# A change to a kernel

A Trainium2 kernel in Tile. Each change is traced through the code before it is run; then its result is given, and at the end why.

## The inputs

From the reference program:

~~~python
D_MODEL = 1024
BATCH = 1
SEQ = 1024
DEPTH = 2
DEC_BATCH = 1
DEC_SEQ = 64
PAST_LEN = 128
CHUNK = 64
N_EVEN = (DEPTH + 1) // 2
N_ODD = DEPTH // 2
A_WIDTH = D_MODEL // 2
A_HEAD_DIM = 64
A_HEADS = A_WIDTH // A_HEAD_DIM
A_DECAY_LORA = 64
A_ICL_LORA = 64
A_GATE_LORA = 128
A_PROJ = 3 * A_WIDTH + A_DECAY_LORA + A_ICL_LORA + A_GATE_LORA
A_NORM_EPS = 64e-5
B_VWIDTH = D_MODEL // 2
B_KWIDTH = B_VWIDTH // 2
B_HEADS = 4
B_KEY_DIM = B_KWIDTH // B_HEADS
B_VAL_DIM = B_VWIDTH // B_HEADS
B_GATE_LORA = 16
B_GATE_NORM = 16.0
B_PROJ = 2 * B_KWIDTH + 2 * B_VWIDTH + B_GATE_LORA
MIX_PROJ = A_PROJ + B_PROJ
C_HEAD_DIM = 64
C_HEADS = D_MODEL // C_HEAD_DIM
C_PAST_CHUNKS = 8
C_PAST_ROWS = C_PAST_CHUNKS * CHUNK
C_BAND = C_PAST_ROWS + CHUNK
C_REL_CLIP = 128
FFN_HIDDEN = ((8 * D_MODEL + 3 * 256 - 1) // (3 * 256)) * 256
LN_EPS = 1e-5
DEEPNORM_ALPHA = (2.0 * DEPTH) ** 0.25
DEEPNORM_BETA = (8.0 * DEPTH) ** -0.25
NEG_INF = -1e30
F32 = jnp.float32
~~~

The reference program's inputs, by name, type and shape:

~~~text
x_prompt: float32 [1, 1024, 1024]
x_sample: float32 [1, 64, 1024]
state_a_wkv: float32 [1, 1, 8, 64, 64]
state_a_shift: float32 [1, 1, 1792]
state_b_gla: float32 [1, 1, 4, 64, 128]
cache_c_k: float32 [1, 1, 16, 128, 64]
cache_c_v: float32 [1, 1, 16, 128, 64]
w_in_mix: float32 [1, 1024, 3344]
a_mu: float32 [1, 1792]
a_w0: float32 [1, 512]
a_w2: float32 [1, 64, 512]
a_a0: float32 [1, 512]
a_a2: float32 [1, 64, 512]
a_g2: float32 [1, 128, 512]
a_k_k: float32 [1, 512]
a_k_a: float32 [1, 512]
a_r_k: float32 [1, 8, 64]
a_ln_w: float32 [1, 512]
a_ln_b: float32 [1, 512]
b_alpha_up: float32 [1, 16, 256]
b_alpha_bias: float32 [1, 256]
b_norm_w: float32 [1, 128]
w_out_mix: float32 [1, 1024, 1024]
c_w_qkv: float32 [1, 1024, 3072]
c_rel_bias: float32 [1, 16, 257]
c_w_o: float32 [1, 1024, 1024]
ln1_w: float32 [2, 1024]
ln1_b: float32 [2, 1024]
ln2_w: float32 [2, 1024]
ln2_b: float32 [2, 1024]
ffn_w_in: float32 [2, 1024, 5632]
ffn_w_out: float32 [2, 2816, 1024]
~~~

## The kernel

This version passes the check below. Parts that the changes do not touch are left out, as marked.

~~~python
from contextlib import ExitStack
from types import SimpleNamespace
import numpy as np
import concourse.bass as bass
import concourse.tile as tile
from concourse import mybir
F32 = mybir.dt.float32
F32R = mybir.dt.float32r
U8 = mybir.dt.uint8
AF = mybir.ActivationFunctionType
ALU = mybir.AluOpType
PS = bass.MemoryType.PSUM
DR = bass.MemoryType.DRAM
D = 1024
# ... lines 15 to 68 left out
class Kern:
# ... lines 70 to 76 left out
    def load_w(self, src, shape):
        nc = self.nc
        raw = self.wp.tile(shape, F32, tag="wr", name="wr", bufs=2)
        self.last_w = nc.sync.dma_start(raw, src).ins
        hi = self.wp.tile(shape, F32R, tag="wh", name="wh", bufs=self.WB)
        lo = self.wp.tile(shape, F32R, tag="wl", name="wl", bufs=self.WB)
# ... lines 83 to 104 left out
    def gemm_ts(self, ps, ws, hi, lo, kts, cols):
        n = len(kts)
        for i, kt in enumerate(kts):
# ... lines 108 to 110 left out
            self.T.matmul(ps, xh, wl, start=False, stop=(lo is None and i == n - 1))
            if lo is not None:
# ... lines 113 to 122 left out
    def setup(self):
        nc, tc, ctx = self.nc, self.tc, self.ctx
        self.WB = 4
# ... lines 126 to 130 left out
        self.wp = ctx.enter_context(tc.tile_pool(name="wp", bufs=2))
# ... lines 132 to 148 left out
        self.NSL, self.slot = 4, 0
# ... lines 150 to 170 left out
    def load_xt(self, hf, src=None, kts=range(8), cols=None, pool=None):
        x, cs = self.xt[hf], cols or slice(0, self.N[hf])
        n = cs.stop - cs.start
        for kt in kts:
            raw = pool.tile([128, n], F32, tag="yr", name="yraw", bufs=8) if pool else self.wp.tile([128, n], F32, tag="wr", name="xraw", bufs=2)
            self.nc.sync.dma_start(raw, self.a[f"xt{hf}"][:, kt, cs] if src is None else src[kt, :, cs])
# ... lines 177 to 242 left out
    def inproj_rwkv(self, hf, pool, w0={}):
        nc, V, A, G, T = self.nc, self.V, self.A, self.G, self.T
        n, c0 = self.N[hf], self.base[hf]
        for ct in (4, 5, 6, 7, 12, 13, 0, 8, 1, 9, 2, 10, 3, 11):
# ... lines 247 to 250 left out
            if ct < 12:
                which, p = ct // 4, ct % 4
                nc.sync.dma_start(self.rkv_d[which, p, :, c0 : c0 + n], xs)
                if which == 1:
# ... lines 255 to 267 left out
            elif ct == 12:
# ... lines 269 to 453 left out
    def rw2(self, sp, u):
# ... lines 455 to 472 left out
        t0 = sp.tile([128, n, 128], F32, tag="t0", name="t0", bufs=1)
# ... lines 474 to 479 left out
        nc.sync.dma_start(t0, self.mats(self.t_d[sl], n))
        u.btt = sp.tile([128, n, 2, 64], F32, tag="btt", name="btt", bufs=3)
        ttt = u.btt[:, :, 0, :]
        for h in range(2):
            A.copy(ttt[QH[h]], t0[QH[h], :, QH[h]])
# ... lines 485 to 491 left out
        for l in range(2):
# ... lines 493 to 496 left out
            if l == 0:
                A.copy(ys, pY)
                for c in range(n):
                    T.matmul(pZ[:, c, :], t0[:, c, :], ys[:, c, :], start=True, stop=True)
# ... lines 501 to 506 left out
    def state(self, sp, p, src=None):
        s = sp.tile([64, 2, 64], F32, tag=f"S{p}", name="S", bufs=2)
        if src is None:
# ... lines 510 to 516 left out
        def st(tag, w, bufs=2, rows=128):
# ... lines 518 to 538 left out
        bs, mv, rstd = st("bs", 12)[:W], st("mv", 4)[:W], st("rstd", 2)[:W]
        u.on = on = st("on", 128)[:W]
# ... lines 541 to 556 left out
        py = self.sbank("py")
# ... lines 558 to 563 left out
    def rwkv(self, hf, sp, n, src, S):
# ... lines 565 to 574 left out
        def three(i):
# ... lines 576 to 580 left out
            elif hf == 0 and c0 == PA - 64 * n:
# ... lines 582 to 651 left out
            G.tensor_tensor(rstd, rstd, self.mhalf, op=ALU.pow)
            A.mul(on, on, rstd)
            ps = self.sbank("gpy")
            T.transpose(ps[:, 256:384], on, self.ident)
            y = sp.tile([128, 2, 64], F32, tag="gy", name="gy", bufs=2)
            V.scalar_tensor_tensor(y, ps[:, 256:384].rearrange("p (h s) -> p h s", h=2), self.gnwh, sg[:, :, cs],
                                   op0=ALU.mult, op1=ALU.mult)
            nc.sync.dma_start(self.yg_d[4 + 2 * p : 6 + 2 * p, :, y0 + 64 * c : y0 + 64 * c + 64].rearrange("k p t -> p k t"), y)
        return S
    def gla(self, hf, sp, n, S):
        nc = self.nc
        def tile(p):
            return sp.tile([128, 128], F32, tag=f"gS{p}", name="gS", bufs=2)
        if S is None:
            S = [None, None]
            for p in range(2):
                s = tile(p)
                nc.sync.dma_start(s, self.a["gla0"][p])
                s = self.gla_unit(sp, p, 1, self.base[0] + SMP, s, SMP)
                nc.sync.dma_start(self.a["s_gla"][p], s)
                S[p] = tile(p)
                self.G.memset(S[p], 0.0)
                yield
        for c in range(0, (PA, NB)[hf] // 64, n):
            for p in range(2):
                S[p] = self.gla_unit(sp, p, n, self.base[hf] + 64 * c, S[p], 64 * c)
                yield
        if hf == 0:
            for p in range(2):
                nc.sync.dma_start(self.gla_d[p], S[p])
    def toks(self, hf):
        n = self.N[hf]
        t = [(i, 128 * i, min(128, n - 128 * i)) for i in range((n + 127) // 128)]
        return [t[i] for i in (2, 0, 3, 1, 4)] if self.paired and hf else t
    def load_acc(self, hf, src, pool):
        acc = {}
        for i, t0, m in self.toks(hf):
            acc[i] = pool.tile([128, D], F32, tag="acc", name="acc", bufs=len(self.toks(hf)))
            self.nc.sync.dma_start(acc[i][:m], src[self.base[hf] + t0 : self.base[hf] + t0 + m, :])
        return acc
    def tsg(self, hf, acc, wsrc, pairs, hi, lo, first, after=None, packed=None, between=None):
        def load(nh):
            ws = []
            for pr in pairs:
                h_, l_ = self.load_w(wsrc(nh, pr), [128, 2, 512])
                ws += [(h_[:, j, :], l_[:, j, :]) for j in range(2)]
            return ws
        kts = [2 * pr + j for pr in pairs for j in range(2)]
        def part(ws, nh, i, t0, m):
            two = packed and m == 64
            ps = self.bank()
            if two:
                self.gemm_ts(ps, ws, packed, None, kts, lambda x: x[:, 0:128])
            else:
                self.gemm_ts(ps[:m], ws, hi, lo, kts, lambda x: x[:, t0 : t0 + m])
            a = acc[i][:m, 512 * nh : 512 * nh + 512]
            if first:
                self.V.scalar_tensor_tensor(a, a, ALPHA, ps[:m], op0=ALU.mult, op1=ALU.add)
            else:
                self.V.tensor_tensor(a, a, ps[:m], op=ALU.add)
            if two:
                self.V.tensor_tensor(a, a, ps[m:], op=ALU.add)
        if after is None or between:
            for nh in range(2):
                ws = load(nh)
                for i, t0, m in self.toks(hf):
# ... lines 718 to 724 stand in the diff
            for i, t0, m in self.toks(hf):
                for nh in range(2):
                    part(ws[nh], nh, i, t0, m)
                after(i)
    def pack(self, pool):
        xt = self.xt[0]
        xs = pool.tile([128, 8, 128], F32R, tag="xpk", name="xpk", bufs=1)
        self.A.copy(xs[:, :, 0:64], xt.hi[:, :, SMP:])
        self.G.tensor_copy(xs[:, :, 64:128], xt.lo[:, :, SMP:])
        return lambda kt: xs[:, kt, :]
    def proj(self, hf, acc, wname, after, pool=None, between=None):
        xt = self.xt[hf]
# ... lines 737 to 743 stand in the diff
            self.nc.sync.dma_start(gb[:, j, :], bass.AP(tensor=src.tensor, offset=src.offset + layer * D, ap=[[0, 128], [1, D]]))
        V, A, G, T = self.V, self.A, self.G, self.T
        xt = self.xt[hf]
        def tile(i):
            t0 = 128 * i
            m = min(128, self.N[hf] - t0)
            a = acc[i][:m]
            halves = []
            bs = self.ap.tile([128, 2, 6], F32, tag="bs", name="bs", bufs=2)[:m]
            for j in range(2):
                V.bn_stats(bs[:, j, :], a[:, 512 * j : 512 * j + 512])
            mv = self.ap.tile([128, 2], F32, tag="mv", name="mv", bufs=2)[:m]
            V.bn_aggr(mv, bs)
            rstd = self.ap.tile([128, 1], F32, tag="rstd", name="rstd", bufs=2)[:m]
            G.tensor_scalar(rstd, mv[:, 1:2], 1.0, 1e-5, op0=ALU.mult, op1=ALU.add)
            G.tensor_tensor(rstd, rstd, self.mhalf[:m], op=ALU.pow)
            for j in range(2):
                c = slice(512 * j, 512 * j + 512)
                V.scalar_tensor_tensor(a[:, c], a[:, c], mv[:, 0:1], gb[:m, 0, c], op0=ALU.subtract, op1=ALU.mult)
                if j == 0:
                    A.mul(a[:, c], a[:, c], rstd)
                    G.tensor_tensor(a[:, c], a[:, c], gb[:m, 1, c], op=ALU.add)
                else:
                    V.scalar_tensor_tensor(a[:, c], a[:, c], rstd, gb[:m, 1, c], op0=ALU.mult, op1=ALU.add)
                if transpose:
                    ps = self.tpsum()
                    for k in range(4):
                        kt = 4 * j + k
                        T.transpose(ps[:, m * k : m * k + m], a[:, 128 * kt : 128 * kt + 128], self.ident[:m, :m])
                    p3 = ps[:, : 4 * m].rearrange("p (k t) -> p k t", k=4)
                    ks, ts = slice(4 * j, 4 * j + 4), slice(t0, t0 + m)
                    if sums is None:
                        self.split(xt.hi[:, ks, ts], xt.lo[:, ks, ts], p3)
                    else:
# ... lines 778 to 784 stand in the diff
    def ffn(self, hf, layer, acc, hp, after, last=None):
        n, xt, V, A = self.N[hf], self.xt[hf], self.V, self.A
        hs = {}
        done = 0
        for j in range(NHT):
            wg = self.load_w(self.a["w_fi"][layer, j], [128, 8, 128])
            wu = self.load_w(self.a["w_fi"][layer, NHT + j], [128, 8, 128])
            sg = self.banks(hf)
            self.gemm_ws(wg, xt, sg)
            t = hp.tile([128, n], F32, tag="ht", name="ht", bufs=2)
            for ps, c0, w in sg:
                A.activation(t[:, c0 : c0 + w], ps, AF.Tanh, scale=0.5)
                V.scalar_tensor_tensor(t[:, c0 : c0 + w], t[:, c0 : c0 + w], 1.0, ps, op0=ALU.add, op1=ALU.mult)
            su = self.banks(hf)
            self.gemm_ws(wu, xt, su)
            for ps, c0, w in su:
                V.scalar_tensor_tensor(t[:, c0 : c0 + w], t[:, c0 : c0 + w], 0.5, ps, op0=ALU.mult, op1=ALU.mult)
            hh = hp.tile([128, SMP + 128 if hf == 0 else n], F32R, tag="hh", name="hh", bufs=self.HB)
            hl = hp.tile([128, SMP if hf == 0 else n], F32R, tag="hl", name="hl", bufs=self.HB)
            A.copy(hh[:, :n], t)
            m = hl.shape[1]
            V.tensor_tensor(hl, t[:, :m], hh[:, :m].bitcast(F32), op=ALU.subtract)
            if hf == 0:
                V.tensor_tensor(hh[:, n : n + 64], t[:, m:n], hh[:, m:n].bitcast(F32), op=ALU.subtract)
            hs[j] = (hh, hl)
            end = j + 1
            if end in self.GROUPS:
                self.tsg(hf, acc, lambda nh, pr: self.a["w_fo"][layer, nh, pr], range(done // 2, end // 2),
                         lambda kt: hs[kt][0], lambda kt: hs[kt][1], done == 0, after() if end == NHT else None,
                         (lambda kt: hs[kt][0][:, SMP : SMP + 128]) if hf == 0 else None, last)
                for i in range(done, end):
                    del hs[i]
                done = end
            yield j
    def s_operands(self, pool, tmp):
        V, A = self.V, self.A
        hi, lo = self.xt[1].hi, self.xt[1].lo
        H = slice(0, 320), slice(320, 640)
        K = slice(0, 4), slice(4, 8)
        x = {"A11": [(t[:, K[0], H[0]]) for t in (hi, lo)], "A12": [(t[:, K[1], H[0]]) for t in (hi, lo)],
             "A22": [(t[:, K[1], H[1]]) for t in (hi, lo)], "S1": [(t[:, K[0], H[1]]) for t in (hi, lo)]}
        for n in ("S2", "S3", "S4"):
            x[n] = [pool.tile([128, 4, 320], F32R, name=n + p, tag=n + p) for p in "hl"]
        held = set()
        def put(n, cs, src, eng=None):
            self.split(x[n][0][:, :, cs], x[n][1][:, :, cs], src, eng)
        def chunk(q, p):
            cs = slice(64 * (q % 5), 64 * (q % 5) + 64)
            own, other = (("A11", "A12"), ("S1", "A22"))[:: 1 if q < 5 else -1]
            here = (q + 5) % 10 in held
            for n, src in zip(own, p):
                if n != "S1" or not here:
                    put(n, cs, src)
            if not here:
                held.add(q)
                return
            def tmp_(n):
                return tmp.tile([128, 4, 64], F32, tag=n, name=n, bufs=1)
            def back(n, t):
                V.tensor_tensor(t, x[n][0][:, :, cs].bitcast(F32), x[n][1][:, :, cs].bitcast(F32), op=ALU.add)
                return t
            c, s, t = tmp_("sc"), tmp_("ss"), tmp_("st")
            u, v = tmp_("su"), s
            if q < 5:
                a11, a12 = p
                back("S1", c)
                V.tensor_tensor(s, c, back("A22", t), op=ALU.add)
            else:
                a11, a12 = back("A11", t), None
                A.copy(c, p[0])
                V.tensor_tensor(s, p[1], c, op=ALU.add)
            put("S1", cs, s, self.G)
            V.tensor_tensor(c, a11, c, op=ALU.subtract)
            put("S3", cs, c, self.G)
            V.tensor_tensor(u, s, a11, op=ALU.subtract)
            put("S2", cs, u, self.G)
            V.tensor_tensor(v, a12 or back("A12", t), u, op=ALU.subtract)
            put("S4", cs, v, self.G)
        def sums(i, p1, p2):
            for e in range(2):
                chunk(2 * i + e, [p[:, :, 64 * e : 64 * e + 64] for p in (p1, p2)])
        return x, sums
    def s_weights(self, j, layer, turn):
        V, A, G, nc = self.V, self.A, self.G, self.nc
# ... lines 869 to 875 stand in the diff
            hi, lo = turn("wh", F32R)[:, :m], turn("wl", F32R)[:, :m]
            A.copy(hi, src)
            V.tensor_tensor(lo, src, hi.bitcast(F32), op=ALU.subtract)
            for i, n in enumerate(names):
                B[n] = hi[:, 4 * i : 4 * i + 4], lo[:, 4 * i : 4 * i + 4]
        put(("B11", "B21"), g)
        G.tensor_tensor(g[:, b1], u[:, b1], g[:, b1], op=ALU.subtract)
        G.tensor_tensor(u[:, b1], u[:, b2], u[:, b1], op=ALU.subtract)
        put(("B22",), u[:, b2])
        G.tensor_tensor(u[:, b2], u[:, b2], g[:, b1], op=ALU.subtract)
        put(("T3", "T2"), u)
# ... lines 887 to 897 stand in the diff
                for kt in range(4):
                    T.matmul(ps, wh[:, kt, :], xh[:, kt, :], start=(first and kt == 0), stop=False, skip_group_check=True)
                    T.matmul(ps, wh[:, kt, :], xl[:, kt, :], start=False, stop=False, skip_group_check=True)
                    T.matmul(ps, wl[:, kt, :], xh[:, kt, :], start=False, stop=(kt == 3), skip_group_check=True)
            def tmp(n, w=320):
                return hp.tile([128, w], F32, tag=n, name=n, bufs=2)
            t = tmp("ht", 640)
            t1, t2 = t[:, :320], t[:, 320:]
            c1, c2, c3 = tmp("c1"), tmp("c2"), tmp("c3")
            product(pa, "A11", "B11", True)
            A.copy(c1, pa)
            product(pc, "S1", "T1", True)
            product(pb, "S2", "T2", True)
            V.tensor_tensor(c1, pb, c1, op=ALU.add)
            V.tensor_tensor(c2, pc, c1, op=ALU.add)
            product(pd, "S3", "T3", True)
            V.tensor_tensor(c3, pd, c2, op=ALU.add)
            product(pe, "S4", "B22", True)
            V.tensor_tensor(c2, pe, c2, op=ALU.add)
            product(pa, "A12", "B21", False)
            A.activation(t1, pa, AF.Tanh, scale=0.5)
            V.scalar_tensor_tensor(t1, t1, 1.0, pa, op0=ALU.add, op1=ALU.mult)
            G.tensor_tensor(t1, t1, c2, op=ALU.mult)
            product(pd, "A22", "T4", False)
            V.tensor_tensor(c1, pd, c1, op=ALU.add)
            A.activation(t2, c1, AF.Tanh, scale=0.5)
            V.scalar_tensor_tensor(t2, t2, 1.0, c1, op0=ALU.add, op1=ALU.mult)
            G.tensor_tensor(t2, t2, c3, op=ALU.mult)
            hh, hl = hidden(j)
            A.activation(hh, t, AF.Copy, scale=0.5)
            V.scalar_tensor_tensor(hl, t, 0.5, hh.bitcast(F32), op0=ALU.mult, op1=ALU.subtract)
            hs[j] = hh, hl
            end = j + 1
            if end in self.GROUPS:
                self.tsg(1, acc, lambda nh, pr: self.a["w_fo"][layer, nh, pr], range(done // 2, end // 2),
                         lambda kt: hs[kt][0], lambda kt: hs[kt][1], done == 0, after() if end == NHT else None)
                for i in range(done, end):
                    del hs[i]
                done = end
    def bias_setup(self, pool):
        nc = self.nc
        r = pool.tile([128, NA], F32, tag="ht", name="r", bufs=2)[0:16, 0:384]
        nc.sync.dma_start(r[:, 127:384], self.a["rel_flip"])
        self.V.tensor_copy(r[:, 0:127], r[:, 127:128].to_broadcast([16, 127]))
        nc.sync.dma_start(self.brow_d, r)
    def bias_copies(self, h):
        self.nc.sync.dma_start(self.bias_d[h], self.brow_d[h : h + 1, :].to_broadcast([128, 384]))
    def cache_setup(self, pool):
        nc, T = self.nc, self.T
        for q in range(4):
            cv = pool.tile([128, 4, 64], F32, tag="ck", name="cv", bufs=1)
            nc.sync.dma_start(cv, self.a["ck_v"][4 * q : 4 * q + 4].rearrange("h t d -> t h d"))
            hl = pool.tile([128, 4, 2, 64], F32R, tag="ckh", name="cvh", bufs=1)
            self.split(hl[:, :, 0, :], hl[:, :, 1, :], cv)
            nc.sync.dma_start(self.vd[1024:1152, 512 * q : 512 * q + 512], hl.rearrange("t h l d -> t (h l d)").bitcast(F32))
        for q in range(2):
            ck = pool.tile([128, 8, 64], F32, tag="ck", name="ck", bufs=1)
            nc.sync.dma_start(ck, self.a["ck_k"][8 * q : 8 * q + 8].rearrange("h t d -> t h d"))
            ps = self.tpsum()
            for k in range(4):
                T.transpose(ps[:, 128 * k : 128 * k + 128], ck[:, 2 * k : 2 * k + 2, :].rearrange("t h d -> t (h d)"), self.ident)
            hi = pool.tile([128, 512], F32R, tag="ckh", name="ckh", bufs=1)
            lo = pool.tile([128, 512], F32R, tag="ckl", name="ckl", bufs=1)
            self.split(hi, lo, ps)
            for l, t in ((0, hi), (1, lo)):
                nc.sync.dma_start(self.kd[l, 512 * q : 512 * q + 512, 1024:1152].rearrange("(k p) t -> p k t", p=128),
                                  t.bitcast(F32).rearrange("p (k t) -> p k t", k=4))
    def kcols(self, hf):
        return [(0, PA, 0), (SMP, 64, 1152)] if hf == 0 else [(0, NB, PA)]
    def qk(self, hf, hp, pool, bufs):
        nc, V, A, T, n, xt = self.nc, self.V, self.A, self.T, self.N[hf], self.xt[hf]
        c0 = self.base[hf]
        for ct in (hp, 8 + hp):
# ... lines 971 to 993 left out
            if hf == 0:
# ... lines 995 to 997 left out
                nc.sync.dma_start(self.a["s_k"][2 * hp : 2 * hp + 2].rearrange("h t d -> t h d"),
                                  kt.rearrange("t (h d) -> t h d", h=2))
            else:
# ... lines 1001 to 1004 left out
                for h in range(2):
                    nc.sync.dma_start(self.a["p_k"][2 * hp + h].rearrange("(j t) d -> t j d", j=4), kt[:, :, h, :])
    def vproj(self, hf, pool, bufs):
        nc, A, V, xt = self.nc, self.A, self.V, self.xt[hf]
        packed = self.pack(pool) if hf == 0 else None
        for nh in range(2):
# ... lines 1011 to 1014 left out
            for i, t0, m in self.toks(hf):
# ... lines 1016 to 1021 left out
                else:
                    self.gemm_ts(ps, ws, xt.h, xt.l, list(range(8)), lambda x: x[:, t0 : t0 + m])
                    f = None
                if hf == 1:
                    r0 = PA + t0
                    dst = self.a["p_v"][8 * nh : 8 * nh + 8, r0 - 512 : r0 - 512 + m, :] if r0 >= 512 else None
                elif t0 == SMP:
                    r0 = 1152
                    dst = self.a["s_v"][8 * nh : 8 * nh + 8]
                else:
                    r0, dst = t0, None
                hl = pool.tile([128, 8, 2, 64], F32R, tag="vh", name="vh", bufs=bufs)
                self.split(hl[:m, :, 0, :], hl[:m, :, 1, :], (ps if f is None else f)[:m].rearrange("t (h d) -> t h d", h=8))
                nc.sync.dma_start(self.vd[r0 : r0 + m, 1024 * nh : 1024 * nh + 1024], hl[:m].rearrange("t h l d -> t (h l d)").bitcast(F32))
                if dst is not None:
                    if f is None:
# ... lines 1038 to 1040 left out
    def attention(self, hf, hp, sp, parts=None):
# ... lines 1042 to 1049 left out
        vs = slice(256 * hp, 256 * hp + 256)
# ... lines 1051 to 1057 left out
        tiles = []
        for q in range((PA, NB)[hf] // 128):
            qt = q + kt0 * hf
            tiles.append((128 * q, 128, [(k, 128 * k, 128) for k in range(max(0, qt - 4), qt + 1)]))
        groups = [tiles[:3], tiles[3:]] if hf else [tiles, [(SMP, 64, [(kt0, PA, 128), (kt0 + 1, PA + 128, 64)])]]
        for h in range(2):
            rows = slice(128 * hp + 64 * h, 128 * hp + 64 * h + 64)
# ... lines 1065 to 1075 left out
            bd = self.bias_d[2 * hp + h]
# ... lines 1077 to 1081 left out
            for grp in groups:
                ng, first = len(grp), grp[0][2][0][0]
                if parts is None:
                    ph, pl = (sp.tile([128, 9, 128], F32R, tag=t, name=t, bufs=self.PB) for t in ("ph", "pl"))
                else:
                    ph, pl = parts[self.turn % len(parts)]
                    self.turn += 1
                for i, (q0, m, keys) in enumerate(grp):
                    nk = sum(kk for _, _, kk in keys)
                    k0 = keys[0][1]
                    b0 = bw - nk if m == 128 else bw - 256
                    qc = slice(q0, q0 + m)
                    np_ = 2 if nk > 512 else 1
                    w = nk // np_
                    sps = self.at_ps.tile([128, 2, 512], F32, tag="s", name="sps", bufs=1)
                    for pz in range(np_):
                        kc = slice(k0 + w * pz, k0 + w * pz + w)
                        T.matmul(sps[:m, pz, :w], qs[:, 0, qc], ks[:, kc], start=True, stop=False)
                        T.matmul(sps[:m, pz, :w], qs[:, 1, qc], ks[:, kc], start=False, stop=True)
                    s = sp.tile([128, bw], F32, tag="s", name="s", bufs=self.QB)
                    mx = sp.tile([128, 4], F32, tag="mx", name="mx", bufs=2)
                    V.tensor_tensor_reduce(
                        s[:m, :nk].rearrange("p (z w) -> p z w", z=np_), sps[:m, :np_, :w],
                        bias[:m, b0 : b0 + nk].rearrange("p (z w) -> p z w", z=np_), 1.0, NEG * 3,
                        op0=ALU.add, op1=ALU.max, accum_out=mx[:m, 0:1])
                    V.tensor_scalar(mx[:m, 1:2], mx[:m, 0:1], -1.0, None, op0=ALU.mult)
                    A.activation(s[:m, :nk], s[:m, :nk], AF.Exp, bias=mx[:m, 1:2], accum_out=mx[:m, 2:3])
                    V.reciprocal(mx[:m, 3:4], mx[:m, 2:3])
                    G.tensor_scalar(s[:m, :nk], s[:m, :nk], mx[:m, 3:4], None, op0=ALU.mult)
                    for j0 in range(0, len(keys), 4):
                        js = keys[j0 : j0 + 4]
                        tp = self.at_ps.tile([128, 512], F32, tag="t", name="tp", bufs=3)
                        for j, (k, _, kk) in enumerate(js):
                            T.transpose(tp[:kk, 128 * j : 128 * j + m], s[:m, 128 * (j0 + j) : 128 * (j0 + j) + kk], self.ident[:m, :m])
                        cnt = len(js)
                        a0 = (js[0][0] - first) * ng + i
                        if m == 128:
                            ops = [(slice(a0, a0 + (cnt - 1) * ng + 1, ng), slice(0, cnt), 128)]
                        else:
                            ops = [(slice(j, j + 1), slice(j, j + 1), kk) for j, (k, _, kk) in enumerate(js)]
                        for dst, src, kk in ops:
                            t3 = tp[:kk].rearrange("p (j q) -> p j q", q=128)[:, src, :m]
                            hi = ph[:kk, dst, :m]
                            A.copy(hi, t3)
                            V.tensor_tensor(pl[:kk, dst, :m], t3, hi.bitcast(F32), op=ALU.subtract)
                op = self.at_ps.tile([128, 512], F32, tag="t", name="op", bufs=3)
                cover = {}
                for i, (q0, m, keys) in enumerate(grp):
                    for k, _, kk in keys:
                        cover.setdefault(k, []).append((i, m, kk))
                order = sorted(cover, key=lambda k: -len(cover[k]))
                for x, k in enumerate(order):
                    i0, (i1, m, kk) = cover[k][0][0], cover[k][-1]
                    a0 = (k - first) * ng
                    wv = vt[:kk, k, h, :]
                    oo = op[:, 128 * i0 : 128 * i1 + m]
                    for l, p in enumerate((ph, pl)):
                        pp = p[:kk, a0 + i0 : a0 + i1 + 1, :m]
                        T.matmul(oo, wv, pp, start=(x + l == 0), stop=(x + l == len(order)))
                q0 = grp[0][0]
                q1 = grp[-1][0] + grp[-1][1]
                t = sp.tile([64, 384], F32, tag="ot", name="ot", bufs=1)
                A.copy(t[:, : q1 - q0], op[64:128, : q1 - q0])
                V.tensor_tensor(o[64 * h : 64 * h + 64, q0:q1], op[0:64, : q1 - q0], t[:, : q1 - q0], op=ALU.add)
        if hf == 0:
            self.split(xt.h(hp), xt.l(hp), o)
        else:
            nc.scalar.dma_start(self.og_d[hp], o)
    def run(self):
        nc, tc, a = self.nc, self.tc, self.a
        self.setup()
        self.wkv_d = self.dp.tile([4, 128, 64], F32, name="wkv_d", tag="wkv_d")
# ... lines 1154 to 1160 stand in the diff
        mc = es_scan.enter_context(tc.tile_pool(name="mc", bufs=1, side="right"))
        es_yr = ExitStack()
        yp = es_yr.enter_context(tc.tile_pool(name="yr", bufs=1))
        w0 = {4: self.load_w(a["w_in"][4], [128, 8, 128])}
        self.load_xt(0, pool=yp)
        for ct in (5, 6):
            w0[ct] = self.load_w(a["w_in"][ct], [128, 8, 128])
        one = es_one.enter_context(tc.tile_pool(name="one", bufs=1))
        self.mixer_consts(mc, one)
        self.inproj_rwkv(0, one, w0)
        sc = es_scan.enter_context(tc.tile_pool(name="sc", bufs=1, side="right"))
        self.IF = 4
        r = self.rwkv(0, sc, 2, None, [])
        for _ in range(4):
            next(r)
        self.inproj_gla(0, one)
        g = self.gla(0, sc, 1, None)
        for _ in r:
            next(g, None)
        for _ in g:
            pass
        self.xt[1] = self.xt_tiles_in(es_one.enter_context(tc.tile_pool(name="xb", bufs=1, side="right")), 8 - NA * 8 // NB)
        self.load_xt(1)
        self.inproj_gla(1, one)
        self.inproj_rwkv(1, one)
        nc.sync.dma_start(a["s_shift"].rearrange("c p -> p c"), self.shS)
        nc.sync.dma_start(a["p_shift"].rearrange("c p -> p c"), self.shP)
        es_one.close()
        self.load_xt(0, self.yg_d, (4, 5, 6, 7, 0, 1, 2, 3), pool=yp)
        es_yr.close()
        self.ap = self.ctx.enter_context(tc.tile_pool(name="ap", bufs=1))
        es_a = ExitStack()
        pa = es_a.enter_context(tc.tile_pool(name="accA", bufs=1))
        acc0 = self.load_acc(0, a["x"], pa)
        xd = lambda hf: (lambda t0, m: self.x_d[self.base[hf] + t0 : self.base[hf] + t0 + m, :])
        gS = []
        for p in range(2):
            s = sc.tile([128, 128], F32, tag=f"gS{p}", name="gS", bufs=2)
            nc.sync.dma_start(s, self.gla_d[p])
            gS.append(s)
        S = []
        g = self.gla(1, sc, 1, gS)
        r = self.rwkv(1, sc, 2, self.wkv_d, S)
        for _ in range(self.PRE):
            next(r)
            next(g)
        self.proj(0, acc0, "w_om", self.layer_norm(0, acc0, "ln1", 0), pa)
        for _ in r:
            next(g, None)
        for _ in g:
            pass
        hp = es_a.enter_context(tc.tile_pool(name="hpA", bufs=1))
        for j in self.ffn(0, 0, acc0, hp, lambda: self.layer_norm(0, acc0, "ln2", 0, xd(0))):
            if j == 6:
                self.bias_setup(hp)
            if 12 <= j < 20:
                for h in range(2 * j - 24, 2 * j - 22):
                    self.bias_copies(h)
            if j == 8:
                with tc.tile_pool(name="as", bufs=1) as asp:
                    self.cache_setup(asp)
        for p in range(4):
            self.wkv_out(sc, S[p], a["p_wkv"][2 * p : 2 * p + 2])
        for p in range(2):
            nc.sync.dma_start(a["p_gla"][p], gS[p])
        es_a.close()
        es_scan.close()
        self.both = True
        xbp = self.ctx.enter_context(tc.tile_pool(name="xb2", bufs=1, side="right"))
        self.xt[1] = self.xt_tiles(xbp, 1)
        es_b = ExitStack()
        accp = es_b.enter_context(tc.tile_pool(name="accB", bufs=1))
        with tc.tile_pool(name="qp", bufs=1) as qp:
            self.vproj(0, qp, 2)
            for hp in range(8):
                if hp == self.JX:
                    with tc.tile_pool(name="yr1", bufs=1, side="right") as yp:
                        self.load_xt(1, self.yg_d, (4, 5, 6, 7, 0, 1, 2, 3), pool=yp)
                    acc1 = self.load_acc(1, a["x"], accp)
                self.qk(0, hp, qp, 2)
        es_ps.close()
        es_at = ExitStack()
        self.at_ps = es_at.enter_context(tc.tile_pool(name="atps", bufs=1, space=PS))
        self.tpsum = lambda: self.at_ps.tile([128, 512], F32, tag="t", name="tps", bufs=3)
        self.proj(1, acc1, "w_om", self.layer_norm(1, acc1, "ln1", 0))
        with tc.tile_pool(name="at0", bufs=1, side="right") as atp:
            for hp in range(8):
                self.attention(0, hp, atp)
        hp = es_b.enter_context(tc.tile_pool(name="hpB", bufs=1))
        f = self.ffn(1, 0, acc1, hp, lambda: self.layer_norm(1, acc1, "ln2", 0, xd(1)))
        for _ in range(self.JO):
            next(f)
        accA = self.ctx.enter_context(tc.tile_pool(name="accA1", bufs=1, side="right"))
        acc0 = self.load_acc(0, self.x_d, accA)
        with tc.tile_pool(name="xs", bufs=1, side="right") as xsp:
            self.proj(0, acc0, "w_o", self.layer_norm(0, acc0, "ln1", 1), xsp)
        for _ in f:
            pass
        es_b.close()
        es_a = ExitStack()
        with tc.tile_pool(name="at1", bufs=1, side="right") as atp:
            es_p = ExitStack()
            pp = es_p.enter_context(tc.tile_pool(name="pp", bufs=1, side="right"))
            pp = [pp.tile([128, 18, 128], F32R, tag=t, name=t, bufs=1) for t in ("ph", "pl")]
            with tc.tile_pool(name="vp1", bufs=1, side="right") as qp:
                self.vproj(1, qp, 2)
            with tc.tile_pool(name="qp1", bufs=1, side="right") as qp:
                for hp in range(8):
                    self.qk(1, hp, qp, 2)
                    if hp in self.AQ:
                        self.attention(1, self.AQ.index(hp), atp, [pp])
            es_p.close()
# ... lines 1273 to 1280 stand in the diff
                    next(f)
        es_at.close()
        self.gp2 = self.ctx.enter_context(tc.tile_pool(name="gp2", bufs=1, space=PS))
        self.tpsum = self.bank
        for j in f:
            if j == self.JM:
                accp = self.ctx.enter_context(tc.tile_pool(name="accB1", bufs=1, side="right"))
                self.xt[1] = self.xt_tiles(xbp, 1)
                with tc.tile_pool(name="yr2", bufs=1, side="right") as yp, tc.issue_after(self.last_w):
                    self.load_xt(1, self.og_d, (4, 5, 6, 7, 0, 1, 2, 3), pool=yp)
                self.paired = True
# ... lines 1292 to 1298 stand in the diff
        spaces = [[t.rearrange("p k t -> p (k t)")[:, NB * i : NB * i + NB] for t in (self.xt[0].hi, self.xt[0].lo)] for i in range(5)]
        turns = {"wr": 0, "wh": 0, "wl": 0}
        def turn(kind, dt):
# ... lines 1302 to 1313 stand in the diff
    d = {"x": x}
    xt = x.T.reshape(8, 128, NA + NB).transpose(1, 0, 2)
    d["xt0"], d["xt1"] = xt[:, :, :NA], xt[:, :, NA:]
    def ws(w):
        return w.reshape(8, 128, -1, 128).transpose(2, 1, 0, 3)
    def ts(w):
        return w.reshape(w.shape[0] // 256, 2, 128, -1, 512).transpose(3, 0, 2, 1, 4)
    wi = g("w_in_mix")[0]
    ga = 1792
    d["w_in"] = ws(np.concatenate([wi[:, :ga], wi[:, ga : ga + 512], wi[:, ga + 1040 :]], 1))
    d["w_gv"] = ts(wi[:, ga + 512 : ga + 1024])[0]
    d["w_xa"] = wi[:, ga + 1024 : ga + 1040].reshape(8, 128, 16).transpose(1, 0, 2)
    d["up2"] = np.concatenate([g("b_alpha_up")[0]] * 2, 0)
    col = lambda v: v.reshape(-1, 128).T
    d["vec"] = np.concatenate(
        [col(g(n).reshape(-1)) for n in ("a_mu", "a_w0", "a_a0", "a_k_k", "a_k_a", "a_r_k")]
        + [col(g(n).reshape(-1)) for n in ("a_ln_w", "a_ln_b", "b_alpha_bias", "b_norm_w", "state_a_shift")], 1)
    z = np.zeros((64, 512), np.float32)
    d["w2z"] = np.concatenate([g("a_w2")[0], z], 0)
    d["a2z"] = np.concatenate([z, g("a_a2")[0]], 0)
    d["g2"] = g("a_g2")[0]
    d["wkv0"] = g("state_a_wkv").reshape(8, 64, 64).transpose(0, 2, 1).reshape(4, 128, 64)
    d["gla0"] = g("state_b_gla").reshape(2, 128, 128)
    d["w_om"] = ts(g("w_out_mix")[0])
    wq = g("c_w_qkv")[0]
    d["w_qk"] = ws(wq[:, :2048])
    d["w_v"] = ts(wq[:, 2048:])
    d["w_o"] = ts(g("c_w_o")[0])
    d["rel_flip"] = g("c_rel_bias")[0][:, ::-1]
    d["ck_k"], d["ck_v"] = g("cache_c_k").reshape(16, 128, 64), g("cache_c_v").reshape(16, 128, 64)
    d["w_fi"] = np.stack([ws(w) for w in g("ffn_w_in")])
    d["w_fo"] = np.stack([ts(w) for w in g("ffn_w_out")])
    for n in ("ln1_w", "ln1_b", "ln2_w", "ln2_b"):
        d[n] = g(n)
    for n, c in make_consts().items():
        d["c_" + n] = c
    return {n: np.ascontiguousarray(v) for n, v in d.items()}
OUTS = (("y_p", (D, D)), ("y_s", (64, D)), ("p_wkv", (8, 64, 64)), ("p_shift", (14, 128)), ("p_gla", (2, 128, 128)),
        ("p_k", (16, 512, 64)), ("p_v", (16, 512, 64)), ("s_wkv", (8, 64, 64)), ("s_shift", (14, 128)),
        ("s_gla", (2, 128, 128)), ("s_k", (16, 64, 64)), ("s_v", (16, 64, 64)))
SHAPES = ((1, 1024, D), (1, 64, D), (1, 1, 8, 64, 64), (1, 1, 1792), (1, 1, 4, 64, 128), (1, 1, 16, 512, 64),
          (1, 1, 16, 512, 64), (1, 1, 8, 64, 64), (1, 1, 1792), (1, 1, 4, 64, 128), (1, 1, 16, 64, 64), (1, 1, 16, 64, 64))
def kernel(**inputs):
    import concourse.bacc as bacc
    from concourse.bass_utils import run_bass_kernel_spmd
    nc = bacc.Bacc("TRN2", target_bir_lowering=False, num_devices=1)
    arrays, aps = {}, {}
    for n, arr in layout(inputs).items():
        arrays[f"in_{n}"] = arr
        aps[n] = nc.dram_tensor(f"in_{n}", arr.shape, mybir.dt.from_np(arr.dtype), kind="ExternalInput").ap()
    for i, (n, shape) in enumerate(OUTS):
        aps[n] = nc.dram_tensor(f"out_{i}_dram", shape, F32, kind="ExternalOutput").ap()
    with tile.TileContext(nc, schedule_with_timeline_sim=True) as tc, ExitStack() as ctx:
        Kern(ctx, tc, aps).run()
    r = run_bass_kernel_spmd(nc, [arrays], core_ids=[0])
    return tuple(np.asarray(r.results[0][f"out_{i}_dram"]).reshape(s) for i, s in enumerate(SHAPES))
~~~

## The check

Each version is built for the chip and then run in the instruction-level simulator with its race detector on. The run must end, and the outputs must be finite and agree with the reference within bounds. A version can fail by a data race, a semaphore race, a deadlock, NaN or inf, wrong values, a read of memory that it has not written, or a refusal by the build. The simulator fills memory that was never written with NaN and refuses most reads of bytes that still belong to an earlier tile. Tile gives a tile its slot at its first write; tiles of one tag take their slots in the order in which the code first writes them, while other ready work may be reordered; a deadlock over slots is found when the kernel is built. The race detector takes semaphore waits and drains, with what follows from them, as order. Queue order serves between TensorE's matmuls and transposes, except in the row-tile case below; on another engine it does not order a compute instruction's write after an earlier compute instruction's read, whatever the distance. It also counts as data races, when nothing orders them, two engines on one PSUM bank and 32-partition quadrant, reads included; two matmuls from different row tiles of one tiling mode into one bank and quadrant; and two Pool instructions in which different Q7 cores both read or both write the same 16 partitions, the cores being counted from each operand's start partition. A wait on an engine's compute instruction covers its earlier compute instructions. Most reads of SBUF or PSUM bytes last written under another tensor's name are refused, padding included.

## Change 1, to the kernel above

~~~diff
--- before.py
+++ after.py
@@ -718,7 +718,7 @@
                     part(ws, nh, i, t0, m)
                     if after and nh:
                         if between is not True:
-                            between()
+                            between(i)
                         after(i)
         else:
             ws = [load(nh) for nh in range(2)]
@@ -737,7 +737,7 @@
         packed = self.pack(pool) if pool else None
         for i, g in enumerate((1, 0)):
             self.tsg(hf, acc, lambda nh, pr: self.a[wname][nh, pr], (2 * g, 2 * g + 1), xt.h, xt.l, i == 0, after if i else None, packed, between)
-    def layer_norm(self, hf, acc, which, layer, out=None, transpose=True, sums=None):
+    def layer_norm(self, hf, acc, which, layer, out=None, transpose=True, sums=None, later=None):
         gb = self.ap.tile([128, 2, D], F32, tag="gb", name="gb", bufs=1)
         for j, s in enumerate("wb"):
             src = self.a[f"{which}_{s}"]
@@ -778,7 +778,9 @@
                         halves.append(p3)
             if sums is not None:
                 sums(i, *halves)
-            if out is not None:
+            if out is not None and later is not None:
+                later.append(lambda: self.nc.sync.dma_start(out(t0, m), a))
+            elif out is not None:
                 self.nc.sync.dma_start(out(t0, m), a)
         return tile
     GROUPS = (4, 8, 12, 16, 18, 22)
@@ -869,7 +871,7 @@
         B = {}
         g, u = (turn("wr", F32) for _ in range(2))
         for t, c in ((g, j), (u, NHT + j)):
-            nc.sync.dma_start(t, self.a["w_fi"][layer, c])
+            self.last_w = nc.sync.dma_start(t, self.a["w_fi"][layer, c]).ins
         b1, b2 = slice(0, 4), slice(4, 8)
         def put(names, src):
             m = src.shape[1]
@@ -887,11 +889,15 @@
         G.tensor_tensor(g[:, b2], g[:, b2], u[:, b2], op=ALU.subtract)
         put(("T1", "T4"), g)
         return B
-    def s_ffn(self, layer, acc, x, hp, hidden, turn, after):
+    def s_ffn(self, layer, acc, x, hp, hidden, turn, after, later):
         V, A, G, T = self.V, self.A, self.G, self.T
         hs, done = {}, 0
         for j in range(NHT):
             B = self.s_weights(j, layer, turn)
+            if j == 1:
+                with self.tc.issue_after(self.last_w):
+                    for store in later:
+                        store()
             pa, pb, pc, pd, pe = (self.bank()[:, :320] for _ in range(5))
             def product(ps, xn, bn, first):
                 (xh, xl), (wh, wl) = x[xn], B[bn]
@@ -1154,7 +1160,7 @@
         self.gla_d = self.dp.tile([2, 128, 128], F32, name="gla_d", tag="gla_d")
         self.JX = 6
         self.PB, self.QB, self.turn, self.AQ = 1, 2, 0, (1, 4)
-        self.HB, self.PRE, self.JO, self.JM = 5, 4, 16, 14
+        self.HB, self.PRE, self.JO, self.JM = 5, 4, 16, 16
         es_scan, es_one, es_ps = ExitStack(), ExitStack(), ExitStack()
         self.sp_ps = es_ps.enter_context(tc.tile_pool(name="scps", bufs=1, space=PS))
         self.tpsum = lambda: self.sbank("tps")
@@ -1273,8 +1279,9 @@
             ph, pl = (xbp.tile([128, 40, 128], F32R, tag=t, name=t, bufs=1) for t in ("xh1", "xl1"))
             parts = [(ph[:, o : o + 18], pl[:, o : o + 18]) for o in (0, 18)]
             hp = es_a.enter_context(tc.tile_pool(name="hpA1", bufs=1))
+            later = []
             outA = lambda t0, m: a["y_s"] if t0 == SMP else a["y_p"][t0 : t0 + m, :]
-            f = self.ffn(0, 1, acc0, hp, lambda: self.layer_norm(0, acc0, "ln2", 1, outA, transpose=False), True)
+            f = self.ffn(0, 1, acc0, hp, lambda: self.layer_norm(0, acc0, "ln2", 1, outA, transpose=False, later=later), True)
             for hp in range(len(self.AQ), 8):
                 self.attention(1, hp, atp, parts)
                 for _ in range(2):
@@ -1292,7 +1299,7 @@
                 acc1 = self.load_acc(1, self.x_d, accp)
                 xs, sums = self.s_operands(self.ctx.enter_context(tc.tile_pool(name="sx", bufs=1, side="right")),
                                            self.ctx.enter_context(tc.tile_pool(name="st", bufs=1, side="right")))
-                self.proj(1, acc1, "w_o", self.layer_norm(1, acc1, "ln1", 1, sums=sums), between=lambda: next(f, None))
+                self.proj(1, acc1, "w_o", self.layer_norm(1, acc1, "ln1", 1, sums=sums), between=lambda i: next(f) if i < 4 else None)
         es_a.close()
         hp = self.ctx.enter_context(tc.tile_pool(name="hpB1", bufs=1))
         outB = lambda t0, m: a["y_p"][PA + t0 : PA + t0 + m, :]
@@ -1302,12 +1309,12 @@
             n = turns[kind]
             turns[kind] += 1
             if kind == "wr":
-                pool, tag, bufs = ((self.wp, "wr", 2), (accA, "acc", 4))[n // 2 % 2]
+                pool, tag, bufs = ((self.wp, "wr", 2), (accA, "acc", 4))[n > 3 and n // 2 % 2]
             else:
-                pool, tag, bufs = (((self.wp, kind, self.WB),) * 4 + ((hp, kind, 1), (accA, "acc", 4)))[n % 6]
+                pool, tag, bufs = (((self.wp, kind, self.WB),) * 4 + ((hp, kind, 1), (accA, "acc", 4)))[n % 6 if n > 11 else n % 5]
             return pool.tile([128, 8, 128], dt, tag=tag, name=kind, bufs=bufs)
         self.s_ffn(1, acc1, xs, hp, lambda j: spaces[j % 5], turn,
-                   lambda: self.layer_norm(1, acc1, "ln2", 1, outB, transpose=False))
+                   lambda: self.layer_norm(1, acc1, "ln2", 1, outB, transpose=False), later)
 def layout(inputs):
     g = lambda n: np.asarray(inputs[n])
     x = np.concatenate([g("x_prompt")[0, :PA], g("x_sample")[0], g("x_prompt")[0, PA:]], 0)
~~~

### Trace

1. The diff in order.
   - tsg: `between()` becomes `between(i)`, where i is the token-tile index.
   - layer_norm: new `later` list; the final store becomes a deferred closure over `out`, `t0`, `m`, `a`.
   - s_weights: `self.last_w` records each w_fi load on the sync queue.
   - s_ffn: new `later` parameter; at j == 1 the stores are issued inside `issue_after(self.last_w)`.
   - JM goes from 14 to 16.
   - run: `later = []`, passed to the ln2 of half 0 and to s_ffn; `between` becomes `lambda i: next(f) if i < 4 else None`.
   - turn: the first "wr" tiles (n ≤ 3) and first "wh"/"wl" tiles (n ≤ 11) stay off the accA tag "acc" (4 bufs).

2. Sizes. FFN_HIDDEN = ((8192 + 767) // 768) * 256 = 11 * 256 = 2816, so there are 22 hidden tiles of 128, which agrees with the last entry of GROUPS. s_operands splits half 1 into 320 + 320, so NB = 640 and PA = 384; half 0 then has 384 + 64 = 448 tokens, hence 4 acc tiles. Half 1 has 5 token tiles.

3. Does `next(f)` without a default raise StopIteration? The attention loop runs hp = 2..7 with two nexts each: yields 0..11. `for j in f` then gives 12, 13, 14, 15, 16. At j == 16 proj runs. Its first tsg call has `after` None, so `if after and nh` is false. The second calls `between(i)` only at nh = 1, with i in the order 2, 0, 3, 1, 4 because `self.paired = True`. Four calls yield 17, 18, 19, 20; i = 4 returns None. The for loop resumes and gets 21, then ends. Nothing is exhausted early, and f is suspended at a yield whenever next is called, so no re-entry occurs.

4. Can the other callers of tsg meet a wrong `between`? ffn passes `last`, either None or True; True is excluded by `if between is not True`. The first three proj calls leave `between` None with `after` set for the second group, which takes the else branch. The new argument reaches only the one-parameter lambda.

5. Weight slots during the interleave (WB = 4). At nh = 1 proj holds two wh and two wl tiles through the token loop, since pairs has two entries. Inside, j = 17 loads wg and wu: four in all. The group ending at 18 has one pair, so it loads one wh at nh = 0 and one at nh = 1, after the gemms on wg and wu have been written. Trips 18, 19 and 20 end no group. The four-load need of later tiles is met by matmuls earlier in code order. The old arrangement passed through the two-pair group ending at 16 here, so the demand is now smaller. j = 21 closes the group 18..21 after proj is over: four hh/hl pairs against HB = 5.

6. Layer norm constants: "gb" has bufs=1. The ln1 gb for proj is built before its loop and last read in after(4). The ln2 gb for half 0 is made by `after() if end == NHT`, at j = 21, later in code. There is no interleaved use, so one slot is enough. PSUM from `self.bank` is likewise not held across `between(i)`, because part() has already consumed its ps.

7. The closure: would all stores use the last tile's values? `tile(i)` is a function, so t0, m and a are fresh per call, and none is rebound after the append. `out` is the layer_norm argument outA. Four stores result: y_p rows 0, 128, 256 and y_s at t0 == SMP. All are appended at j = 21, before s_ffn is called.

8. Do those bytes survive until the stores? `a` is a view of acc0, allocated from accA, entered on `self.ctx`, so `es_a.close()` does not free it. accA's tag "acc" is taken again only through turn.
   - "wr": two per trip. n = 0..3 give index False, thus wp; n = 4, 5 (j = 2) give 4 // 2 % 2 = 0, wp; n = 6, 7 (j = 3) give 1, accA.
   - "wh"/"wl": put is called four times per trip. n = 0..11 (j = 0..2) use n % 5, values 0..4, never 5. n = 12..16 give 0..4; n = 17 (j = 4) gives 5, accA.

   The first reuse is at j = 3. The stores are traced at j = 1 after s_weights(1), so each is an accessor before any new tile wants its slot, and Tile's release of the old tile depends on it. The order of the reusing load after the store's completion is a Tile-generated wait.

9. Does the NoSync edge make a cycle? last_w at that point is the u load of j = 1, "wr" n = 3 in wp, on nc.sync as the stores are. No GROUPS entry is 1, so no load_w intervenes. That load waits for n = 0 and n = 1 to be released, that is for the j = 0 vector, scalar and Pool work in s_weights(0), which needs wh/wl slots n = 0..3. Those free up after f's last tsg matmuls. None of this reads a deferred store or needs an "acc" slot of accA, so the edge points backward in time only.

10. wh slots inside s_ffn. j = 1 uses n = 4 from hp and 5, 6, 7 from wp; j = 2 uses 8 from wp, 9 from hp (its single slot waits for n = 4, last read by the "A12"/"B21" product of j = 1), then 10, 11 from wp. j = 3 takes 12..15, all wp: four buffers. All four B tiles of a trip are live together, and at most four are in wp, so each trip fits. n = 16 takes hp again, long after n = 9's readers. On "acc": wr 6, 7; wh and wl 17; wr 10, 11 at j = 5; wh and wl 23. Each reuse waits for an earlier trip's readers, already traced.

11. Shapes: [128, 8, 128] is 4096 bytes a partition, equal to [128, 1024] fp32, so tags do not grow. JM moves the opening of accB1, yr2, sx and st within the same nest of open pools. `load_xt` there follows the wu load of j = 16. At that point the attention loop has already finished tracing its use of the xh1/xl1 parts.

12. Engines: the deferred stores are plain SBUF-to-DRAM DMAs on sync, to y_p rows and y_s that no other traced store overlaps (outB starts at PA). Data dependencies on a's final Pool and Vector writes are tracked by Tile.

13. Weighing. No fault was met. The riskiest access is the late read of acc0's slots, closed by the new indices in turn (`n > 3 and n // 2 % 2`, `n % 6 if n > 11 else n % 5`), which keep accA unused until j = 3, after the stores at j = 1. The second risk, an exhausted f, is closed by JM = 16 with four nexts. The forecast is a pass.

Verdict before the run: it passes the check (chance of passing: 88 in 100).

### Result

The version passed the check. It also gave the right result on a Trainium2 chip.

## Why change 1 passed

A near version deadlocked:

~~~text
DeadlockException: Deadlock detected!
Tile wr_29265 (needed by I-29267, InstDMACopy from kernel.py::874) is waiting for a slot of tag 'acc' of pool 'accA1' (bufs=4); all of that tag's slots are held by acc_20265, acc_20267, acc_20269, acc_20271.
Tile gb_28547 (needed by I-28548, InstDMACopy from kernel.py::744) is waiting for a slot of tag 'gb' (without tag= or offset=, a tile's tag is its name) of pool 'ap' (bufs=1); all of that tag's slots are held by gb_27802.
Tile wr_28999 (needed by I-29001, InstDMACopy from kernel.py::874) is waiting for a slot of tag 'wr' (without tag= or offset=, a tile's tag is its name) of pool 'wp' (bufs=2); all of that tag's slots are held by wr_28868, wr_28869.
[cut]
~~~

From that version to this one:

~~~diff
--- before.py
+++ after.py
@@ -1161,5 +1161,5 @@
         self.JX = 6
         self.PB, self.QB, self.turn, self.AQ = 1, 2, 0, (1, 4)
-        self.HB, self.PRE, self.JO, self.JM = 5, 4, 16, 17
+        self.HB, self.PRE, self.JO, self.JM = 5, 4, 16, 16
         es_scan, es_one, es_ps = ExitStack(), ExitStack(), ExitStack()
         self.sp_ps = es_ps.enter_context(tc.tile_pool(name="scps", bufs=1, space=PS))
~~~

The easiest place to break is tag "gb": `bufs=1`, shared by the ln1 norm that `proj` runs for half 1 and the ln2 norm that `after() if end == NHT` builds at j = 21. Tile first writes tiles of one tag in code order, and a slot frees only after its last reader.

With `self.JM` at 16, `next(f) if i < 4 else None` makes four calls, for tiles 2, 0, 3, 1, yielding 17 to 20. Trip 21 comes from the outer `for j in f`, after ln1's last reader, `after(4)`.

At 17 the fourth call yields 21. The ln2 gb, and norms reading it, then precede ln1's `after(1)` and `after(4)` in the code. The message shows this: `gb_28547` waits for `gb_27802`.

What closes the cycle is likely the shared "bs", "mv" and "rstd" tags (two buffers each). The ln2 norms hold those slots until their gb arrives, and ln1's tiles 1 and 4 queue behind them, though those tiles must finish to free `gb_27802`. The cut message does not name that pair. The four `acc_` tiles holding accA1 and `wr_28868`/`wr_28869` look like consequences downstream.

The deciding rule, one slot and first writes in code order, comes from the code and Tile's slot behaviour.

The trace in hindsight. The forecast was right. Steps 3 and 6 decided it: yields 17, 18, 19, 20 inside `proj`, 21 outside, hence no interleaved use of the single gb slot. Step 6 did not spell out that one more trip would break it, and step 13 named the late stores and an exhausted f as the main risks instead. Step 11 leans on `xt_tiles`, whose body is left out. The pass settles the doubts on the turn indices and on `issue_after`: neither makes a slot cycle in this version.

To carry over. When a generator's trips are interleaved into another loop, count which trip the last inner call reaches, and check that no trip inside first-writes a new tile of a one-buffer tag whose current tile the outer loop still has to read.
